# A change to a kernel

A Trainium2 kernel in raw Bass. Each change is traced through the code before it is run; then its result is given, and at the end why.

## The inputs

From the reference program:

~~~python
D_MODEL = 1024
BATCH = 1
SEQ = 512
DEPTH = 1
GRID_W = 64
CTX_LEN = 256
GLA_HEADS = 4
GLA_DK = 64
GLA_DV = 128
GLA_WIDTH = GLA_HEADS * GLA_DV
GATE_RANK = 16
GATE_NORMALIZER = 16.0
CHUNK = 64
POOL_WINDOWS = (2, 4, 8, 16)
POOL_GROUP = 128
POOL_WIDTH = POOL_GROUP * len(POOL_WINDOWS)
MIX_WIDTH = GLA_WIDTH + POOL_WIDTH
Q_COLS = GLA_HEADS * GLA_DK
K_COLS = GLA_HEADS * GLA_DK
V_COLS = GLA_WIDTH
G_COLS = GLA_WIDTH
A_COLS = 2 * GATE_RANK
P_COLS = POOL_WIDTH
OFF_K = Q_COLS
OFF_V = OFF_K + K_COLS
OFF_G = OFF_V + V_COLS
OFF_A = OFF_G + G_COLS
OFF_P = OFF_A + A_COLS
IN_COLS = OFF_P + P_COLS
N_GROUPS = 4
EXPERTS_PER_GROUP = 8
N_EXPERTS = N_GROUPS * EXPERTS_PER_GROUP
TOP_K_INNER = 2
D_EXPERT = 256
EPS = 1e-6
DEPTH_2 = 2
N_A_LAYERS = DEPTH_2 // 2
N_B_LAYERS = DEPTH_2 - N_A_LAYERS
GDN_HEADS = 8
GDN_DK = 128
GDN_DV = 128
GDN_KDIM = GDN_HEADS * GDN_DK
GDN_VDIM = GDN_HEADS * GDN_DV
QKV_DIM = 2 * GDN_KDIM + GDN_VDIM
CONV_WIDTH = 4
SB_HEADS = 8
def setup_inputs(seed=0):
    out = dict(first_inputs(seed))
    for name, value in second_inputs(seed + 1).items():
        if name != "x":
            out[name + "_2"] = value
    return out
def setup_inputs(seed=0):
    import zlib
    import numpy as np
    out = dict(_drawn_inputs(seed))
    spreads = {}
    factors = {'attn_norm_2': 5.377,
     'ffn_norm_2': 5.193,
     'gdn_o_gain_2': 8.0,
     'kv_norm_2': 23.134,
     'k_gain_2': 22.888,
     'sb_q_gain_2': 26.708}
    for name, (base, spread) in spreads.items():
        noise = np.random.default_rng([zlib.crc32(name.encode()), seed]).standard_normal(out[name].shape)
        drawn = base * np.exp(spread * noise) if base else spread * noise
        out[name] = __import__('jax').numpy.asarray(drawn.astype(out[name].dtype))
    for name, factor in factors.items():
        out[name] = (out[name] * factor).astype(out[name].dtype)
    return out
~~~

## The kernel

This version passes the check below. Parts that the changes do not touch are left out, as marked.

~~~python
from contextlib import ExitStack
import numpy as np
import concourse.bass as bass
from concourse import mybir
F32 = mybir.dt.float32
U8 = mybir.dt.uint8
ALU = mybir.AluOpType
ACT = mybir.ActivationFunctionType
AX = mybir.AxisListType
P = 128
D = 1024
KT = D // P
# ... lines 13 to 25 left out
LEVELS = 6
# ... lines 27 to 39 left out
TABLES = Cols([("ident", P), ("ones", P), ("incl", P), ("strict", P), ("after", P),
               ("glaf", P), ("glab", P), ("level", P * (LEVELS + 1)), ("rank", 8), ("resetg", TA), ("resetd", T),
# ... lines 42 to 46 left out
def tables():
# ... lines 48 to 57 left out
    lv = t[:, TABLES["level"]].reshape(P, LEVELS + 1, P)
    for n in range(LEVELS + 1):
        s = 1 << n
        lv[:, n] = (j // (2 * s) == i // (2 * s)) & (j % (2 * s) < s) & (i % (2 * s) >= s)
    t[:, TABLES["level"]] = lv.reshape(P, -1)
# ... lines 63 to 74 left out
def program(nc, xT, ctxT, stream, small, params, heads8, wdec, table, outT):
    with ExitStack() as ctx:
# ... lines 77 to 116 left out
                    src = flat(stream[bass.ds(i * SLOTS + b, 1)].rearrange("a p n -> p a n"))
                sp.dma_start(ring[:, s, :], src).then_inc(block_in[s], 16)
            while issued[0] < SLOTS and issued[0] < upto_block:
                one(issued[0])
                issued[0] += 1
            turns = (upto_block - issued[0]) // SLOTS
            if turns > 1:
                with sp.Fori(0, turns) as i:
                    for j in range(SLOTS):
                        one(issued[0] + j, i)
                issued[0] += turns * SLOTS
            while issued[0] < upto_block:
                one(issued[0])
                issued[0] += 1
        def block_here(pe, b, later=None):
            v = 16 * (b // SLOTS + 1)
            pe.wait_ge(block_in[b % SLOTS], v if later is None else later * 16 + v)
            return ring[:, b % SLOTS, :]
        def dense_tile(pe, w, act, out):
# ... lines 136 to 141 stand in the diff
        x_in = sem("x_in")
        hctx = sb("hctx", [P, KT, CTX])
        hand = ExitStack()
        cs = sb("cs", [P, 8, 2], on=hand)
        cs_ready = sem("cs_ready")
        mod_ready = sem("mod_ready")
        with nc.Block() as block:
            @block.scalar
            def _(act):
                act.dma_start(par[:, :], params).then_inc(small_in, 16)
                act.dma_start(sml[:, :], small).then_inc(small_in, 16)
                act.dma_start(tab[:, :], table).then_inc(small_in, 16)
                act.dma_start(ab8[:, :], heads8).then_inc(small_in, 16)
                act.dma_start(res[:, :, :], xT.rearrange("(k p) t -> p k t", p=P)).then_inc(x_in, 16)
                act.dma_start(hctx[:, :, :], ctxT.rearrange("(k p) t -> p k t", p=P)).then_inc(x_in, 16)
                act.wait_ge(small_in, 64)
                act.activation(cs[:, :, :], par[:, PARAMS["cvec"]].rearrange("p (k c) -> p k c", c=2),
                               ACT.Silu).then_inc(cs_ready, 1)
            @block.sync
            def _(sp):
                load_blocks(sp, STREAM["k"].start + SLOTS)
            @block.tensor
# ... lines 164 to 170 stand in the diff
                            m = pe.matmul(ps[:, 0, 2 * j:2 * j + 2], w[:, k * P:(k + 1) * P], cs[:, k, :],
                                          start=k == 0, stop=k == KT - 1)
                        m.then_inc(blocks_done, 1)
# ... lines 174 to 179 stand in the diff
                                     ps[:, 0, 0:16].rearrange("p (n c) -> p n c", c=2),
                                     par[:, bass.ds(i * 8, 8)].unsqueeze(2).to_broadcast([P, 8, 2]),
                                     ALU.add).then_inc(mod_ready, 1)
        hand.close()
        def norm(name, src, dst, gain, shift=None, n=T, first_wait=None):
            with ExitStack() as st:
                sq = sb(name + "_sq", [P, KT, n], on=st)
                rs = sb(name + "_rs", [P, n], on=st)
                squared, summed, root, scaled = (sem(name + s) for s in ("_squared", "_summed", "_root", "_scaled"))
                with nc.Block() as block:
                    @block.scalar
                    def _(act):
                        if first_wait:
                            act.wait_ge(*first_wait)
                        for k in range(KT):
                            act.activation(sq[:, k, :], src[:, k, :], ACT.Square).then_inc(squared, 1)
                        act.wait_ge(root, 1)
                        act.activation(rs[:, :], rs[:, :], ACT.Sqrt).then_inc(root, 1)
                        if shift is not None:
# ... lines 199 to 202 left out
                    def _(pe):
                        for k in range(KT):
                            pe.wait_ge(squared, k + 1)
                            m = pe.matmul(ps[:, 0, 0:n], ones, sq[:, k, :], start=k == 0, stop=k == KT - 1)
                        m.then_inc(summed, 1)
                    @block.vector
                    def _(ve):
                        ve.wait_ge(summed, 1)
# ... lines 211 to 214 left out
                        ve.wait_ge(squared, KT)
# ... lines 216 to 317 left out
        with nc.Block() as block:
# ... lines 319 to 351 left out
            def _(ve):
# ... lines 353 to 358 left out
                for dp in range(4):
                    pair, back = dp % 2, dp // 2
# ... lines 361 to 377 left out
                    for h in range(2):
                        r = slice(64 * h, 64 * h + 64)
                        step(ve.tensor_tensor(qbm[r, dp, h, :], qT[r, pair, :], e1[r, :], ALU.mult))
                    step(ve.tensor_tensor(kb[:, dp, :], kT[:, pair, 0:T], e2, ALU.mult))
                    step(ve.tensor_tensor(kst[:, dp, :], kT[:, pair, :], lg[:, :], ALU.mult))
# ... lines 383 to 386 left out
        with nc.Block() as block:
            @block.tensor
            def _(pe):
                for s in range(STEPS):
# ... lines 391 to 399 left out
                    for pair in range(2):
                        if s >= 2:
                            pe.wait_ge(ds_used, 8 * (s - 2) + 4 * pair + 4)
                        for d in range(2):
                            c = chunk_of(d, s)
                            m = pe.matmul(ps[:, 2 + u + 2 * pair, d * 256:d * 256 + 256],
                                          kstT[:, u, 2 * d + pair, c % 2, :],
                                          vtok[:, c // 2, pair * 256:pair * 256 + 256], start=True, stop=True)
# ... lines 408 to 421 left out
            def _(ve):
                for s in range(STEPS):
                    for pair in range(2):
                        ve.wait_ge(ds_done, 2 * s + pair + 1)
                        if s:
                            ve.wait_ge(ds_used, 8 * (s - 1) + 4 * pair + 4)
                        for d in range(2):
                            dp = 2 * d + pair
                            c = chunk_of(d, s)
                            for h in range(2):
                                r = slice(64 * h, 64 * h + 64)
                                o = d * 256 + h * P
                                ve.scalar_tensor_tensor(SS[r, dp, s + 1, :], SS[r, dp, s, :], tot[r, dp, c:c + 1],
                                                        ps[r, 2 + s % 2 + 2 * pair, o:o + P],
# ... lines 436 to 440 left out
        sc_zero, sc_done, sc_kept, o_done, o_kept = (sem(n) for n in ("sc_zero", "sc_done", "sc_kept", "o_done", "o_kept"))
        with nc.Block() as block:
# ... lines 443 to 446 left out
            def _(pe):
                for t in range(TT):
# ... lines 449 to 458 left out
                    if t >= 2:
                        pe.wait_ge(o_kept, t - 1)
# ... lines 461 to 474 left out
                    m.then_inc(o_done, 1)
            @block.vector
            def _(ve):
# ... lines 478 to 480 left out
                for t in range(TT):
                    if t >= 2:
                        ve.wait_ge(o_done, t - 1)
# ... lines 484 to 490 left out
            def _(act):
                for t in range(TT):
                    act.wait_ge(o_done, t + 1)
                    act.activation(oT[:, :, t * P:(t + 1) * P],
                                   ps[:, 4 + t % 2, :].rearrange("p (h i) -> p h i", h=4), ACT.Copy).then_inc(o_kept, 1)
# ... lines 496 to 671 left out
        silu_done, act_ready, out_done, acc_done, acc_zero = (
            sem(n) for n in ("silu_done", "act_ready", "out_done", "acc_done", "acc_zero"))
        with nc.Block() as block:
# ... lines 675 to 678 left out
            def _(pe):
                with pe.Fori(0, NEXP // 4) as i:
                    for u in range(4):
# ... lines 682 to 687 left out
                        for n in range(8):
                            t, half = n // 2, n % 2
                            pe.wait_ge(acc_done, e * 8 + n + 1)
# ... lines 691 to 701 left out
                        for f in range(2):
                            act.wait_ge(blocks_done, i * 24 + BE + 6 * u + 2 * f + 1)
                            act.wait_ge(act_ready, i * 8 + 2 * u + f + 1)
                            act.activation(sg[:, f, :], ps[:, 2 * f, :], ACT.Silu).then_inc(silu_done, 1)
            @block.vector
            def _(ve):
                ve.sem_inc(act_ready, 2)
                ve.sem_inc(acc_done, 4)
                ve.memset(acc, 0.0).then_inc(acc_zero, 1)
                ve.wait_ge(acc_zero, 1)
                with ve.Fori(0, NEXP // 4) as i:
                    for u in range(4):
                        for f in range(2):
                            ve.wait_ge(silu_done, i * 8 + 2 * u + f + 1)
                            ve.wait_ge(blocks_done, i * 24 + BE + 6 * u + 2 * f + 2)
                            ve.tensor_tensor(hid[:, f, :], sg[:, f, :], ps[:, 2 * f + 1, :], ALU.mult).then_inc(act_ready, 1)
                        for n in range(8):
                            t, half = n // 2, n % 2
                            if n < 7:
# ... lines 721 to 727 stand in the diff
        y_done, y_added = sem("y_done"), sem("y_added")
        with nc.Block() as block:
            @block.tensor
            def _(pe):
                for k in range(KT):
                    for t in range(TT):
                        m = pe.transpose(ps[:, k, t * P:(t + 1) * P],
                                         acc[:, t, k // 4, (k % 4) * P:(k % 4 + 1) * P], ident)
                    m.then_inc(y_done, 1)
            @block.vector
            def _(ve):
                for k in range(KT):
                    ve.wait_ge(y_done, k + 1)
                    ve.scalar_tensor_tensor(res[:, k, :], ps[:, k, :], mod[:, 40 + k, 0:1], res[:, k, :],
                                            ALU.mult, ALU.add).then_inc(y_added, 1)
        moe.close()
        norm("fin", res, res, lambda k: col("final", k))
        retire()
        norm("gn", res, hn, lambda k: col("attn", k))
# ... lines 747 to 799 left out
                step(ve.nop())
                ve.wait_ge(ab_act, 6)
                step(ve.tensor_tensor(rows[:, 2, :], rows[:, 1, :], rows[:, 3, :], ALU.mult))
                ve.wait_ge(ab_tr, 1)
                ve.tensor_copy(gcols[:, :, :, :].rearrange("p a t h -> p (a t h)"), ps[:, 2, 0:96]).then_inc(ab_cols, 1)
        st = gdn.enter_context(ExitStack())
        cin = sb("cin", [P, 2, 3, T + 3], on=st)
        cv = sb("cv", [P, 2, 3, T], on=st)
        sq = hctx[:, :, :].rearrange("p (u j b) t -> p u j (b t)", u=2, j=2)
        rs = sb("g_rs", [P, 2, 2, T], on=st)
        BG = STREAM["gdn"].start
        cin_zero = sem("cin_zero")
        (copied, gated_z, conv_step, conved, silued, squared, summed, mean_read, rooted, qk_step, qk_done) = (
            [sem(f"g_{n}{u}") for u in range(2)] for n in
            ("copied", "gated_z", "conv_step", "conved", "silued", "squared", "summed", "mean_read", "rooted",
             "qk_step", "qk_done"))
        with nc.Block() as block:
            @block.sync
            def _(sp):
# ... lines 819 to 824 stand in the diff
                with pe.Fori(0, HEADS // 2) as i:
# ... lines 826 to 840 stand in the diff
                with act.Fori(0, HEADS // 2) as i:
# ... lines 842 to 865 stand in the diff
                ve.wait_ge(cin_zero, 1)
# ... lines 867 to 896 stand in the diff
        st.close()
        def tiles(x):
            return x.rearrange("p (n i) -> p n i", n=TT)
        def every_tile(mask):
            return mask.unsqueeze(1).to_broadcast([P, TT, P])
        KD = sb("KD", [P, HEADS, T], on=gdn)
        AT = hn
        st = gdn.enter_context(ExitStack())
        rowm = hctx[:, :, :].rearrange("p (u a b) t -> p u a (b t)", u=2, a=2)
        dm, aT_, bmT, mm_, tn, tT = (sb(f"inv_{n}", [P, 2, T], on=st) for n in ("dm", "aT", "bmT", "m", "t", "tT"))
        ks = sb("ks", [P, 2, T], on=st)
        vs = sml[:, 0:2 * T].rearrange("p (u t) -> p u t", u=2)
        names = ("staged", "rowed", "spread", "diff", "expd", "exprow", "paired", "dve", "qdec", "t_tr", "kv_tr",
                 "t_copy", "kv_ready", "masked", "m_done", "m_copy", "xy_done", "updated", "fin_done", "fin_kept")
        S = {n: [sem(f"i_{n}{u}") for u in range(2)] for n in names}
        with nc.Block() as block:
            @block.scalar
            def _(act):
# ... lines 915 to 921 stand in the diff
                    for u in range(2):
                        act.wait_ge(S["diff"][u], i * 2 + 2)
# ... lines 924 to 952 stand in the diff
            @block.vector
            def _(ve):
                with ve.Fori(0, HEADS // 2) as i:
                    heads = [bass.ds(i * 2 + u, 1) for u in range(2)]
                    def bycol(a, u):
                        return gcols[:, a, :, heads[u]].to_broadcast([P, TT, P])
                    for u in range(2):
                        for a in range(2):
# ... lines 961 to 982 stand in the diff
                            elif step == 3:
                                ins = ve.tensor_tensor(aT_[:, u, :], ps[:, 4 * u + 1, :], aT_[:, u, :], ALU.mult)
                            elif step == 4:
                                ins = ve.tensor_tensor(aT_[:, u, :], ps[:, 4 * u + 2, :], aT_[:, u, :], ALU.mult)
                            elif step == 5:
                                m0 = TABLES.at["level"][0]
                                ins = ve.tensor_tensor(t, at, every_tile(tab[:, m0:m0 + P]), ALU.mult)
# ... lines 990 to 1002 stand in the diff
                                         ).then_inc(S["kv_ready"][u], 1)
                        ve.tensor_tensor(tiles(ks[:, u, :]), ktok, bycol(2, u), ALU.mult).then_inc(S["kv_ready"][u], 1)
# ... lines 1005 to 1018 stand in the diff
            @block.tensor
            def _(pe):
                def four(out, lhsT, rhs):
                    for n in range(TT):
                        c = slice(n * P, (n + 1) * P)
                        m = pe.matmul(out[:, c], lhsT[:, c], rhs[:, c], start=True, stop=True)
                    return m
                with pe.Fori(0, HEADS // 2) as i:
# ... lines 1027 to 1040 stand in the diff
                            m = pe.matmul(B[u][3][:, n * P:(n + 1) * P], ks[:, u, n * P:(n + 1) * P], flat(q),
# ... lines 1042 to 1053 stand in the diff
                            m = pe.transpose(B[u][1][:, c], vs[:, u, c], ident)
# ... lines 1055 to 1072 stand in the diff
        retire()
        st = gdn.enter_context(ExitStack())
        St = sb("St", [P, HEADS, P], on=st)
        vn = sb("vn", [P, HEADS, P], on=st)
        s_zero, ws_done, vn_done, so_done, sd_done, o_kept2 = (
            [sem(f"{n}{g}") for g in range(2)] for n in ("s_zero", "ws_done", "vn_done", "so_done", "sd_done", "o_kept2"))
        s_next = [sem(f"s_next{g}") for g in range(2)]
        with nc.Block() as block:
            @block.tensor
            def _(pe):
                for n in range(TT):
                    c = slice(n * P, (n + 1) * P)
                    for g in range(2):
                        pe.wait_ge(s_next[g], 2 * n + 1)
                        for h in range(4):
                            m = pe.matmul(ps[:, g, h * P:(h + 1) * P], K[:, 4 * g + h, c], St[:, 4 * g + h, :],
                                          start=True, stop=True)
                        m.then_inc(ws_done[g], 1)
                    for g in range(2):
                        pe.wait_ge(vn_done[g], n + 1)
# ... lines 1093 to 1168 left out
        def feed_forward(layer):
            norm(f"fn{layer}", res, hn, lambda k: col("ffn", 8 * layer + k))
            with ExitStack() as st:
# ... lines 1172 to 1177 left out
                with nc.Block() as block:
# ... lines 1179 to 1212 left out
                    def _(ve):
                        ve.sem_inc(act_ready, 4)
# ... lines 1215 to 1238 left out
        def heads_normed(name, src, dst, gain, first_block):
            squared, summed, mean_read, rooted, step, done = (
                sem(f"{name}_{n}") for n in ("squared", "summed", "mean_read", "rooted", "step", "done"))
            with nc.Block() as block:
# ... lines 1243 to 1246 left out
                def _(pe):
                    for q in (0, 4):
# ... lines 1249 to 1252 left out
                        for h in range(q, q + 4):
                            pe.wait_ge(squared, h + 1)
                            if q:
                                pe.wait_ge(mean_read, h - 3)
                            pe.matmul(ps[:, 4 + h % 4, :], ones, sq[:, h, :], start=True, stop=True).then_inc(summed, 1)
                @block.scalar
                def _(act):
                    for q in (0, 4):
                        for h in range(q, q + 4):
                            act.wait_ge(blocks_done, first_block + h + 1)
                            act.activation(sq[:, h, :], ps[:, h % 4, :], ACT.Square).then_inc(squared, 1)
                        for h in range(q, q + 4):
                            act.wait_ge(mean_read, h + 1)
                            act.activation(rs[:, h, :], rs[:, h, :], ACT.Sqrt).then_inc(rooted, 1)
                @block.vector
                def _(ve):
                    for q in (0, 4):
                        for h in range(q, q + 4):
                            ve.wait_ge(summed, h + 1)
                            ve.tensor_scalar(rs[:, h, :], ps[:, 4 + h % 4, :], 1.0 / P, EPS, ALU.mult, ALU.add
                                             ).then_inc(mean_read, 1)
                        for h in range(q, q + 4):
                            ve.wait_ge(rooted, h + 1)
                            ve.reciprocal(rs[:, h, :], rs[:, h, :]).then_inc(step, 1)
                            ve.wait_ge(step, h + 1)
                            ve.wait_ge(squared, h + 1)
# ... lines 1279 to 1298 left out
                act.wait_ge(blocks_done, BV2 + KT)
                for n in range(8):
                    act.activation(mix[:, n, :], ps[:, n, :], ACT.Copy).then_inc(v_kept, 1)
        heads_normed("qh", hn, Q, col("qgain"), STREAM["sbq"].start)
        st.close()
        WIDTH = [T - a * P for a in range(TT)]
        OFF = [sum(WIDTH[:a]) for a in range(TT)]
        PACKED = sum(WIDTH)
        scale = float(P) ** -0.5
        st = sbt.enter_context(ExitStack())
        ks = sb("a_ks", [P, 2, T], on=st)
        vs = sb("a_vs", [P, 2, TT, P], on=st)
        lo, sp_, ln = (sb(f"a_{n}", [P, 2, PACKED], on=st) for n in ("lo", "sp", "ln"))
        names = ("staged", "z_done", "abs_done", "ln_done", "z_read", "summed", "fail_ready", "rest_done", "log_a",
                 "exp_done", "att_ready", "o_done", "o_kept")
        A = {n: [sem(f"a_{n}{u}") for u in range(2)] for n in names}
        with nc.Block() as block:
            @block.scalar
            def _(act):
# ... lines 1318 to 1355 stand in the diff
            @block.vector
# ... lines 1357 to 1377 stand in the diff
                                             ).then_inc(A["log_a"][u], 1)
            @block.tensor
            def _(pe):
# ... lines 1381 to 1394 stand in the diff
                                              tab[:, TABLES["after"]] if a == b else ones,
                                              sp_[:, u, OFF[b]:OFF[b] + WIDTH[b]], start=a == b, stop=a == b,
# ... lines 1397 to 1403 stand in the diff
                        m.then_inc(A["o_done"][u], 1)
        st.close()
        project_out("sbout", Q, STREAM["sbout"].start, None, STREAM["gu1"].start + SLOTS)
        sbt.close()
        feed_forward(1)
        stored = sem("stored")
        with nc.Block() as block:
            @block.sync
            def _(sp):
                sp.dma_start(outT.rearrange("(k p) t -> p k t", p=P), res[:, :, :]).then_inc(stored, 16)
                sp.wait_ge(stored, 16)
def kernel(**inputs):
    import concourse.bacc as bacc
    from concourse.bass_utils import run_bass_kernel_spmd
    a = {k: np.asarray(v) for k, v in inputs.items()}
    def by_tile(w):
        return w.reshape(KT, P, -1, P).transpose(2, 1, 0, 3).reshape(-1, P, 1024)
    def by_row(w):
        return w.reshape(-1, P, 1024)
# ... lines 1423 to 1463 left out
~~~

## The check

Each version is built for the chip and then run in the instruction-level simulator with its race detector on. The run must end, and the outputs must be finite and agree with the reference within bounds. A version can fail by a data race, a semaphore race, a deadlock, NaN or inf, wrong values, a read of memory that it has not written, or a refusal by the build. The simulator fills memory that was never written with NaN and refuses most reads of bytes that still belong to an earlier tile.

## Change 1, to the kernel above

~~~diff
--- before.py
+++ after.py
@@ -136,6 +136,10 @@
             for k in range(KT):
                 m = pe.matmul(out, w[:, k * P:(k + 1) * P], act[:, k, :], start=k == 0, stop=k == KT - 1)
             m.then_inc(blocks_done, 1)
+        def credit(pool, sems):
+            for pair in sems:
+                for s in pair:
+                    pool.sem_inc(s, 1)
         def apart(eng):
             eng.wait_ge(small_in, 64)
         small_in = kept_sem("small_in")
@@ -164,7 +168,7 @@
             def _(pe):
                 pe.wait_ge(cs_ready, 1)
                 with pe.Fori(0, 6) as i:
-                    pe.wait_ge(mod_ready, i)
+                    pe.wait_ge(mod_ready, i + 1)
                     for j in range(SLOTS):
                         w = block_here(pe, j, i)
                         for k in range(KT):
@@ -174,6 +178,7 @@
             @block.vector
             def _(ve):
                 ve.wait_ge(small_in, 64)
+                ve.sem_inc(mod_ready, 1)
                 with ve.Fori(0, 6) as i:
                     ve.wait_ge(blocks_done, i * SLOTS + SLOTS)
                     ve.tensor_tensor(mod[:, bass.ds(i * 8, 8), :],
@@ -721,7 +726,7 @@
                                 ve.wait_ge(out_done, i * 28 + 7 * u + n + 1)
                             else:
                                 ve.wait_ge(blocks_done, i * 24 + BE + 6 * u + 6)
-                            ve.wait_ge(acc_done, i * 32 + 8 * u + n + 4 - 7 if u or n >= 3 else i * 32)
+                            ve.wait_ge(acc_done, i * 32 + max(8 * u + n - 3, 1))
                             ve.scalar_tensor_tensor(acc[:, t, half, :], ps[:, 4 + n % 4, :],
                                                     flat(gates[:, t:t + 1, bass.ds(i * 4 + u, 1)].rearrange("p a n -> p n a")),
                                                     acc[:, t, half, :], ALU.mult, ALU.add).then_inc(acc_done, 1)
@@ -819,6 +824,8 @@
                 load_blocks(sp, STREAM["gdnout"].start + SLOTS)
             @block.gpsimd
             def _(pool):
+                credit(pool, (copied, gated_z, conv_step, conved, silued, squared, summed, mean_read, rooted, qk_step,
+                              qk_done))
                 pool.memset(cin[:, :, :, 0:3], 0.0).then_inc(cin_zero, 1)
             @block.tensor
             def _(pe):
@@ -826,15 +833,15 @@
                     for u in range(2):
                         for j in range(4):
                             if j < 2:
-                                pe.wait_ge(mean_read[u], i * 2)
+                                pe.wait_ge(mean_read[u], i * 2 + 1)
                             elif j == 2:
-                                pe.wait_ge(copied[u], i * 3)
+                                pe.wait_ge(copied[u], i * 3 + 1)
                             else:
-                                pe.wait_ge(gated_z[u], i)
+                                pe.wait_ge(gated_z[u], i + 1)
                             dense_tile(pe, block_here(pe, BG + 4 * u + j, i), hn, ps[:, 4 * u + j, :])
                     for u in range(2):
                         for j in range(2):
-                            pe.wait_ge(squared[u], i * 2 + j + 1)
+                            pe.wait_ge(squared[u], i * 2 + j + 2)
                             pe.matmul(ps[:, 4 * u + j, :], ones, sq[:, u, j, :], start=True, stop=True).then_inc(summed[u], 1)
             @block.scalar
             def _(act):
@@ -842,24 +849,24 @@
                     for u in range(2):
                         for j in range(3):
                             act.wait_ge(blocks_done, i * 8 + BG + 4 * u + j + 1)
-                            act.wait_ge(conved[u], i * 3)
+                            act.wait_ge(conved[u], i * 3 + 1)
                             act.activation(cin[:, u, j, 3:], ps[:, 4 * u + j, :], ACT.Copy).then_inc(copied[u], 1)
                         act.wait_ge(blocks_done, i * 8 + BG + 4 * u + 4)
                         apart(act)
                         act.activation(flat(Z[:, bass.ds(i * 2 + u, 1), :]), ps[:, 4 * u + 3, :], ACT.Silu).then_inc(gated_z[u], 1)
                     for u in range(2):
                         for j in range(3):
-                            act.wait_ge(conved[u], i * 3 + j + 1)
+                            act.wait_ge(conved[u], i * 3 + j + 2)
                             apart(act)
                             out = cv[:, u, j, :] if j < 2 else flat(V[:, bass.ds(i * 2 + u, 1), :])
                             act.activation(out, cv[:, u, j, :], ACT.Silu).then_inc(silued[u], 1)
                         for j in range(2):
-                            act.wait_ge(silued[u], i * 3 + j + 1)
-                            act.wait_ge(summed[u], i * 2)
+                            act.wait_ge(silued[u], i * 3 + j + 2)
+                            act.wait_ge(summed[u], i * 2 + 1)
                             act.activation(sq[:, u, j, :], cv[:, u, j, :], ACT.Square).then_inc(squared[u], 1)
                     for u in range(2):
                         for j in range(2):
-                            act.wait_ge(mean_read[u], i * 2 + j + 1)
+                            act.wait_ge(mean_read[u], i * 2 + j + 2)
                             act.activation(rs[:, u, j, :], rs[:, u, j, :], ACT.Sqrt).then_inc(rooted[u], 1)
             @block.vector
             def _(ve):
@@ -867,30 +874,30 @@
                 with ve.Fori(0, HEADS // 2) as i:
                     for u in range(2):
                         for j in range(3):
-                            ve.wait_ge(copied[u], i * 3 + j + 1)
+                            ve.wait_ge(copied[u], i * 3 + j + 2)
                             if j == 2:
-                                ve.wait_ge(silued[u], i * 3)
+                                ve.wait_ge(silued[u], i * 3 + 1)
                             else:
-                                ve.wait_ge(squared[u], i * 2)
+                                ve.wait_ge(squared[u], i * 2 + 1)
                             for w in range(4):
                                 tap = par[:, bass.ds((i * 2 + u) * 4 + PARAMS.at["conv"][0] + 32 * j + w, 1)]
                                 if w == 0:
                                     ins = ve.tensor_scalar(cv[:, u, j, :], cin[:, u, j, 0:T], tap, None, ALU.mult)
                                 else:
-                                    ve.wait_ge(conv_step[u], i * 9 + 3 * j + w)
+                                    ve.wait_ge(conv_step[u], i * 9 + 3 * j + w + 1)
                                     ins = ve.scalar_tensor_tensor(cv[:, u, j, :], cin[:, u, j, w:w + T], tap,
                                                                   cv[:, u, j, :], ALU.mult, ALU.add)
                                 ins.then_inc(conv_step[u] if w < 3 else conved[u], 1)
                     for u in range(2):
                         for j in range(2):
-                            ve.wait_ge(summed[u], i * 2 + j + 1)
-                            ve.wait_ge(qk_done[u], i * 2)
+                            ve.wait_ge(summed[u], i * 2 + j + 2)
+                            ve.wait_ge(qk_done[u], i * 2 + 1)
                             ve.tensor_scalar(rs[:, u, j, :], ps[:, 4 * u + j, :], EPS, None, ALU.add).then_inc(mean_read[u], 1)
                     for u in range(2):
                         for j in range(2):
-                            ve.wait_ge(rooted[u], i * 2 + j + 1)
+                            ve.wait_ge(rooted[u], i * 2 + j + 2)
                             ve.reciprocal(rs[:, u, j, :], rs[:, u, j, :]).then_inc(qk_step[u], 1)
-                            ve.wait_ge(qk_step[u], i * 2 + j + 1)
+                            ve.wait_ge(qk_step[u], i * 2 + j + 2)
                             ve.scalar_tensor_tensor(flat((Q, K)[j][:, bass.ds(i * 2 + u, 1), :]), cv[:, u, j, :],
                                                     (P ** -0.5, 1.0)[j], rs[:, u, j, :], ALU.mult, ALU.mult
                                                     ).then_inc(qk_done[u], 1)
@@ -915,7 +922,7 @@
                 with act.Fori(0, HEADS // 2) as i:
                     heads = [bass.ds(i * 2 + u, 1) for u in range(2)]
                     for u in range(2):
-                        act.wait_ge(S["fin_done"][u], i)
+                        act.wait_ge(S["fin_done"][u], i + 1)
                         apart(act)
                         act.activation(ks[:, u, :], flat(K[:, heads[u], :]), ACT.Copy).then_inc(S["staged"][u], 1)
                         act.activation(vs[:, u, :], flat(V[:, heads[u], :]), ACT.Copy).then_inc(S["staged"][u], 1)
@@ -924,29 +931,30 @@
                         act.activation(mm_[:, u, :], ps[:, 4 * u, :], ACT.Exp).then_inc(S["exprow"][u], 1)
                         act.activation(dm[:, u, :], dm[:, u, :], ACT.Exp).then_inc(S["expd"][u], 1)
                     for u in range(2):
-                        act.wait_ge(S["t_tr"][u], i + 1)
+                        act.wait_ge(S["t_tr"][u], i + 2)
                         act.activation(tn[:, u, :], ps[:, 4 * u + 2, :], ACT.Copy).then_inc(S["t_copy"][u], 1)
                     for lv in range(1, LEVELS + 1):
                         for u in range(2):
-                            act.wait_ge(S["m_done"][u], i * LEVELS + lv)
+                            act.wait_ge(S["m_done"][u], i * LEVELS + lv + 1)
                             if lv == 1:
-                                act.wait_ge(S["qdec"][u], i + 1)
+                                act.wait_ge(S["qdec"][u], i + 2)
                             act.activation(mm_[:, u, :], ps[:, 4 * u + 2, :], ACT.Copy).then_inc(S["m_copy"][u], 1)
             @block.gpsimd
             def _(pool):
+                credit(pool, S.values())
                 with pool.Fori(0, HEADS // 2) as i:
                     heads = [bass.ds(i * 2 + u, 1) for u in range(2)]
                     for u in range(2):
-                        pool.wait_ge(S["exprow"][u], i + 1)
-                        pool.wait_ge(S["paired"][u], i + 1)
+                        pool.wait_ge(S["exprow"][u], i + 2)
+                        pool.wait_ge(S["paired"][u], i + 2)
                         apart(pool)
                         q = flat(Q[:, heads[u], :])
                         pool.tensor_tensor(q, q, mm_[:, u, :], ALU.mult).then_inc(S["qdec"][u], 1)
                     for lv in range(1, LEVELS + 1):
                         for u in range(2):
                             if lv == 1:
-                                pool.wait_ge(S["dve"][u], i * 8 + 8)
-                            pool.wait_ge(S["m_done"][u], i * LEVELS + lv - 1)
+                                pool.wait_ge(S["dve"][u], i * 8 + 8 + 1)
+                            pool.wait_ge(S["m_done"][u], i * LEVELS + lv - 1 + 1)
                             m0 = TABLES.at["level"][0] + lv * P
                             pool.tensor_tensor(tiles(bmT[:, u, :]), tiles(aT_[:, u, :]),
                                                every_tile(tab[:, m0:m0 + P]), ALU.mult).then_inc(S["masked"][u], 1)
@@ -961,22 +969,22 @@
                             ve.tensor_scalar(rowm[0:8, u, a, :], rows[:, a, :], tab[0:8, heads[u]], None,
                                              ALU.mult).then_inc(S["rowed"][u], 1)
                     for u in range(2):
-                        ve.wait_ge(S["spread"][u], i + 1)
+                        ve.wait_ge(S["spread"][u], i + 2)
                         ve.tensor_tensor(tiles(dm[:, u, :]), tiles(ps[:, 4 * u, :]), bycol(0, u), ALU.subtract
                                          ).then_inc(S["diff"][u], 1)
                     for u in range(2):
-                        ve.wait_ge(S["diff"][u], i * 2 + 1)
+                        ve.wait_ge(S["diff"][u], i * 2 + 2)
                         ve.tensor_scalar(dm[:, u, :], dm[:, u, :], 0.0, None, ALU.min).then_inc(S["diff"][u], 1)
                     for step in range(8):
                         for u in range(2):
                             d, at, t = tiles(dm[:, u, :]), tiles(aT_[:, u, :]), tiles(tT[:, u, :])
                             if step:
-                                ve.wait_ge(S["dve"][u], i * 8 + step)
+                                ve.wait_ge(S["dve"][u], i * 8 + step + 1)
                             if step == 0:
-                                ve.wait_ge(S["expd"][u], i + 1)
+                                ve.wait_ge(S["expd"][u], i + 2)
                                 ins = ve.tensor_tensor(d, d, every_tile(tab[:, TABLES["incl"]]), ALU.mult)
                             elif step == 1:
-                                ve.wait_ge(S["paired"][u], i + 1)
+                                ve.wait_ge(S["paired"][u], i + 2)
                                 ins = ve.tensor_tensor(flat(AT[:, heads[u], :]), ps[:, 4 * u + 3, :], dm[:, u, :], ALU.mult)
                             elif step == 2:
                                 ins = ve.tensor_tensor(at, d, every_tile(tab[:, TABLES["strict"]]), ALU.mult)
@@ -990,13 +998,13 @@
                             elif step == 6:
                                 ins = ve.tensor_tensor(t, every_tile(ident), t, ALU.subtract)
                             else:
-                                ve.wait_ge(S["exprow"][u], i + 1)
+                                ve.wait_ge(S["exprow"][u], i + 2)
                                 apart(ve)
                                 ins = ve.tensor_copy(egl[:, heads[u], :].rearrange("p a n -> p n a"),
                                                      tiles(mm_[:, u, :])[:, :, P - 1:P])
                             ins.then_inc(S["dve"][u], 1)
                     for u in range(2):
-                        ve.wait_ge(S["kv_tr"][u], i + 1)
+                        ve.wait_ge(S["kv_tr"][u], i + 2)
                         ktok, vtok_ = tiles(ps[:, 4 * u, :]), tiles(ps[:, 4 * u + 1, :])
                         ve.tensor_tensor(flat(KD[:, heads[u], :]).rearrange("p (n i) -> p n i", n=TT), ktok,
                                          tiles(dm[:, u, :])[:, :, P - 1:P].to_broadcast([P, TT, P]), ALU.mult
@@ -1005,14 +1013,14 @@
                         ve.tensor_tensor(tiles(vs[:, u, :]), vtok_, bycol(1, u), ALU.mult).then_inc(S["kv_ready"][u], 1)
                     for lv in range(1, LEVELS + 1):
                         for u in range(2):
-                            ve.wait_ge(S["xy_done"][u], i * LEVELS + lv)
+                            ve.wait_ge(S["xy_done"][u], i * LEVELS + lv + 1)
                             ve.tensor_tensor(tT[:, u, :], tT[:, u, :], ps[:, 4 * u + 2, :], ALU.subtract
                                              ).then_inc(S["updated"][u], 1)
                             if lv < LEVELS:
                                 ve.tensor_tensor(tn[:, u, :], tn[:, u, :], ps[:, 4 * u + 3, :], ALU.subtract
                                                  ).then_inc(S["updated"][u], 1)
                     for u in range(2):
-                        ve.wait_ge(S["fin_done"][u], i + 1)
+                        ve.wait_ge(S["fin_done"][u], i + 2)
                         for n, keep in enumerate((V, K)):
                             ve.tensor_scalar(flat(keep[:, heads[u], :]), ps[:, 4 * u + n, :], 1.0, None, ALU.mult
                                              ).then_inc(S["fin_kept"][u], 1)
@@ -1027,14 +1035,14 @@
                     heads = [bass.ds(i * 2 + u, 1) for u in range(2)]
                     B = [[ps[:, 4 * u + n, :] for n in range(4)] for u in range(2)]
                     for u in range(2):
-                        pe.wait_ge(S["rowed"][u], i * 2 + 2)
-                        pe.wait_ge(S["fin_kept"][u], i * 2)
+                        pe.wait_ge(S["rowed"][u], i * 2 + 2 + 1)
+                        pe.wait_ge(S["fin_kept"][u], i * 2 + 1)
                         for a in range(2):
                             m = pe.matmul(B[u][a], tab[0:8, TABLES["ones"]], rowm[0:8, u, a, :], start=True, stop=True)
                         m.then_inc(S["spread"][u], 1)
                     for u in range(2):
-                        pe.wait_ge(S["staged"][u], i * 2 + 2)
-                        pe.wait_ge(S["updated"][u], i * (2 * LEVELS - 1))
+                        pe.wait_ge(S["staged"][u], i * 2 + 2 + 1)
+                        pe.wait_ge(S["updated"][u], i * (2 * LEVELS - 1) + 1)
                         four(B[u][2], ks[:, u, :], ks[:, u, :])
                         for n in range(TT):
                             q = Q[:, heads[u], n * P:(n + 1) * P]
@@ -1042,12 +1050,12 @@
                                           start=True, stop=True)
                         m.then_inc(S["paired"][u], 1)
                     for u in range(2):
-                        pe.wait_ge(S["dve"][u], i * 8 + 7)
+                        pe.wait_ge(S["dve"][u], i * 8 + 7 + 1)
                         for n in range(TT):
                             c = slice(n * P, (n + 1) * P)
                             m = pe.transpose(B[u][2][:, c], tT[:, u, c], ident)
                         m.then_inc(S["t_tr"][u], 1)
-                        pe.wait_ge(S["exprow"][u], i + 1)
+                        pe.wait_ge(S["exprow"][u], i + 2)
                         for n in range(TT):
                             c = slice(n * P, (n + 1) * P)
                             pe.transpose(B[u][0][:, c], ks[:, u, c], ident)
@@ -1055,18 +1063,18 @@
                         m.then_inc(S["kv_tr"][u], 1)
                     for lv in range(1, LEVELS + 1):
                         for u in range(2):
-                            pe.wait_ge(S["masked"][u], i * LEVELS + lv)
-                            pe.wait_ge(S["t_copy"][u], i + 1)
-                            pe.wait_ge(S["updated"][u], i * (2 * LEVELS - 1) + 2 * (lv - 1))
+                            pe.wait_ge(S["masked"][u], i * LEVELS + lv + 1)
+                            pe.wait_ge(S["t_copy"][u], i + 2)
+                            pe.wait_ge(S["updated"][u], i * (2 * LEVELS - 1) + 2 * (lv - 1) + 1)
                             four(B[u][2], bmT[:, u, :], tn[:, u, :]).then_inc(S["m_done"][u], 1)
                         for u in range(2):
-                            pe.wait_ge(S["m_copy"][u], i * LEVELS + lv)
+                            pe.wait_ge(S["m_copy"][u], i * LEVELS + lv + 1)
                             if lv < LEVELS:
                                 four(B[u][3], tT[:, u, :], mm_[:, u, :])
                             four(B[u][2], mm_[:, u, :], tT[:, u, :]).then_inc(S["xy_done"][u], 1)
                     for u in range(2):
-                        pe.wait_ge(S["updated"][u], i * (2 * LEVELS - 1) + 2 * LEVELS - 1)
-                        pe.wait_ge(S["kv_ready"][u], i * 3 + 3)
+                        pe.wait_ge(S["updated"][u], i * (2 * LEVELS - 1) + 2 * LEVELS - 1 + 1)
+                        pe.wait_ge(S["kv_ready"][u], i * 3 + 3 + 1)
                         four(B[u][0], tT[:, u, :], vs[:, u, :])
                         four(B[u][1], ks[:, u, :], tT[:, u, :]).then_inc(S["fin_done"][u], 1)
         st.close()
@@ -1318,38 +1326,39 @@
                 with act.Fori(0, HEADS // 2) as i:
                     heads = [bass.ds(i * 2 + u, 1) for u in range(2)]
                     for u in range(2):
-                        act.wait_ge(A["o_done"][u], i)
+                        act.wait_ge(A["o_done"][u], i + 1)
                         apart(act)
                         act.activation(ks[:, u, :], flat(K[:, heads[u], :]), ACT.Copy).then_inc(A["staged"][u], 1)
                         act.activation(vs[:, u, :, :], V[:, :, heads[u], :].rearrange("p t a d -> p t (a d)"), ACT.Copy
                                        ).then_inc(A["staged"][u], 1)
                     for u in range(2):
-                        act.wait_ge(A["z_done"][u], i + 1)
+                        act.wait_ge(A["z_done"][u], i + 2)
                         for a in range(TT):
                             act.activation(ln[:, u, OFF[a]:OFF[a] + WIDTH[a]], ps[:, 4 * u + a, 0:WIDTH[a]], ACT.Abs,
                                            scale=scale).then_inc(A["abs_done"][u], 1)
                     for u in range(2):
-                        act.wait_ge(A["abs_done"][u], i * 4 + 4)
+                        act.wait_ge(A["abs_done"][u], i * 4 + 4 + 1)
                         act.activation(ln[:, u, :], ln[:, u, :], ACT.Exp, scale=-1.0).then_inc(A["ln_done"][u], 1)
-                        act.wait_ge(A["ln_done"][u], i * 2 + 1)
+                        act.wait_ge(A["ln_done"][u], i * 2 + 2)
                         act.activation(ln[:, u, :], ln[:, u, :], ACT.Ln, bias=1.0).then_inc(A["ln_done"][u], 1)
                     for u in range(2):
-                        act.wait_ge(A["log_a"][u], i * 4 + 4)
+                        act.wait_ge(A["log_a"][u], i * 4 + 4 + 1)
                         act.activation(lo[:, u, :], lo[:, u, :], ACT.Exp).then_inc(A["exp_done"][u], 1)
                     for u in range(2):
-                        act.wait_ge(A["o_done"][u], i + 1)
+                        act.wait_ge(A["o_done"][u], i + 2)
                         apart(act)
                         act.activation(flat(Q[:, heads[u], :]), ps[:, 4 * u, :], ACT.Copy).then_inc(A["o_kept"][u], 1)
             @block.gpsimd
             def _(pool):
+                credit(pool, A.values())
                 with pool.Fori(0, HEADS // 2) as i:
                     for u in range(2):
-                        pool.wait_ge(A["summed"][u], i * 2 + 2)
+                        pool.wait_ge(A["summed"][u], i * 2 + 2 + 1)
                         for a in range(TT):
                             d = sp_[:, u, OFF[a]:OFF[a] + P]
                             pool.tensor_tensor(d, d, tab[:, TABLES["strict"]], ALU.mult).then_inc(A["fail_ready"][u], 1)
                     for u in range(2):
-                        pool.wait_ge(A["exp_done"][u], i + 1)
+                        pool.wait_ge(A["exp_done"][u], i + 2)
                         for a in range(TT):
                             d = lo[:, u, OFF[a]:OFF[a] + P]
                             pool.tensor_tensor(d, d, tab[:, TABLES["strict"]], ALU.mult).then_inc(A["att_ready"][u], 1)
@@ -1357,21 +1366,21 @@
             def _(ve):
                 with ve.Fori(0, HEADS // 2) as i:
                     for u in range(2):
-                        ve.wait_ge(A["o_done"][u], i)
+                        ve.wait_ge(A["o_done"][u], i + 1)
                         for a in range(TT):
                             c = slice(OFF[a], OFF[a] + WIDTH[a])
                             z = ps[:, 4 * u + a, 0:WIDTH[a]]
-                            ve.wait_ge(A["abs_done"][u], i * 4 + a + 1)
+                            ve.wait_ge(A["abs_done"][u], i * 4 + a + 2)
                             ve.tensor_scalar(lo[:, u, c], z, scale, 0.0, ALU.mult, ALU.min).then_inc(A["z_read"][u], 1)
                             ve.tensor_scalar(sp_[:, u, c], z, scale, 0.0, ALU.mult, ALU.max).then_inc(A["z_read"][u], 1)
                     for u in range(2):
-                        ve.wait_ge(A["z_read"][u], i * 8 + 8)
-                        ve.wait_ge(A["ln_done"][u], i * 2 + 2)
+                        ve.wait_ge(A["z_read"][u], i * 8 + 8 + 1)
+                        ve.wait_ge(A["ln_done"][u], i * 2 + 2 + 1)
                         ve.tensor_tensor(sp_[:, u, :], sp_[:, u, :], ln[:, u, :], ALU.add).then_inc(A["summed"][u], 1)
                         ve.tensor_tensor(lo[:, u, :], lo[:, u, :], ln[:, u, :], ALU.subtract).then_inc(A["summed"][u], 1)
                     for u in range(2):
-                        ve.wait_ge(A["summed"][u], i * 2 + 2)
-                        ve.wait_ge(A["rest_done"][u], i + 1)
+                        ve.wait_ge(A["summed"][u], i * 2 + 2 + 1)
+                        ve.wait_ge(A["rest_done"][u], i + 2)
                         for a in range(TT):
                             c = slice(OFF[a], OFF[a] + WIDTH[a])
                             ve.tensor_tensor(lo[:, u, c], lo[:, u, c], ps[:, 4 * u + a, 0:WIDTH[a]], ALU.subtract
@@ -1381,14 +1390,14 @@
                 with pe.Fori(0, HEADS // 2) as i:
                     heads = [bass.ds(i * 2 + u, 1) for u in range(2)]
                     for u in range(2):
-                        pe.wait_ge(A["staged"][u], i * 2 + 2)
-                        pe.wait_ge(A["o_kept"][u], i)
+                        pe.wait_ge(A["staged"][u], i * 2 + 2 + 1)
+                        pe.wait_ge(A["o_kept"][u], i + 1)
                         for a in range(TT):
                             m = pe.matmul(ps[:, 4 * u + a, 0:WIDTH[a]], ks[:, u, a * P:(a + 1) * P],
                                           flat(Q[:, heads[u], a * P:T]), start=True, stop=True)
                         m.then_inc(A["z_done"][u], 1)
                     for u in range(2):
-                        pe.wait_ge(A["fail_ready"][u], i * 4 + 4)
+                        pe.wait_ge(A["fail_ready"][u], i * 4 + 4 + 1)
                         for a in range(TT):
                             for b in range(a, TT):
                                 m = pe.matmul(ps[:, 4 * u + a, (b - a) * P:WIDTH[a]],
@@ -1397,7 +1406,7 @@
                                               skip_group_check=a != b)
                         m.then_inc(A["rest_done"][u], 1)
                     for u in range(2):
-                        pe.wait_ge(A["att_ready"][u], i * 4 + 4)
+                        pe.wait_ge(A["att_ready"][u], i * 4 + 4 + 1)
                         for a in range(TT):
                             m = pe.matmul(ps[:, 4 * u, a * P:T], vs[:, u, a, :], lo[:, u, OFF[a]:OFF[a] + WIDTH[a]],
                                           start=a == 0, stop=a == 0, skip_group_check=a != 0)
~~~

### Trace

1. Hunks in diff order.
- 136: adds `credit(pool, sems)`, one `sem_inc` of 1 per semaphore of each pair.
- 164, 174: `mod_ready` starts at 1 by a VectorE `sem_inc`; the TensorE wait becomes `i + 1`.
- 721: the `acc_done` wait becomes `i * 32 + max(8 * u + n - 3, 1)`.
- 819 to 867: credits for eleven gdn pairs; waits raised by 1; `cin`, `cv`, `rs`, `sq`, all eight banks.
- 915 to 1055: credits for every pair in `S`; waits raised by 1; `dm`, `mm_`, `aT_`, `tT`, `tn`, `ks`, `vs`, banks 4u to 4u+3.
- 1318 to 1397: credits for every pair in `A`; waits raised by 1; `ln`, `lo`, `sp_`, `ks`, `vs`.

2. `mod_ready`. VectorE performs `ve.sem_inc(mod_ready, 1)` after `small_in`, then one increment per trip. TensorE at i=0 waits for 1, at i=3 for 4 (credit plus three trips), at i=5 for 6. Each requires bank 0 to have been read by trip i-1. VectorE waits on `small_in` first, which depends only on DMAs. No cycle arises; both increments come from one engine.

3. `acc_done`. It starts at 4 by `ve.sem_inc(acc_done, 4)` on the same engine. The previous write to the same `acc` slice is eight operations back, so the value needed is 32i + 8u + n - 3. For i=0, u=0, n=0..3 the new wait is 1, met by the 4. At u=1, n=0 it is 5, which is the first result. At i=1, u=0, n=0 it is 33 where 29 would suffice; the value reached after trip 0 is 36. At i=1, n=4 it is 33, exact. Stricter but never beyond what VectorE has already issued, so it closes.

4. The gdn block: can an engine increment a credited semaphore before its credit, so that another increment meets a wait? The credit order is `copied`, `gated_z`, `conv_step`, `conved`, ..., `qk_done`, then `memset(...).then_inc(cin_zero, 1)`.
- VectorE starts with `ve.wait_ge(cin_zero, 1)`, behind all credits.
- ScalarE's first `copied[0]` increment follows `act.wait_ge(conved[u], i * 3 + 1)`. At i=0 only the credit can give `conved[0]` = 1, since VectorE's own increments need `copied` at 2. `copied` and `gated_z` are credited before `conved`.
- TensorE's first tiles wait for `mean_read` = 1, which is credited after `copied` and `gated_z`. Its `summed` increments follow `squared` = 2, which follows VectorE work.
This ordering holds.

5. The gdn values. `conved` gets three per trip: at i=0, j=0 the post-convolution wait is 2, credit plus one; at i=3, j=2 it is 13 = 1 + 9 + 3. `conv_step` gets nine per trip: the wait for j=0, w=1 is 2, the last at i=3, j=2, w=3 is 27+6+3+1 = 37, and the total is 1+36 = 37. `squared`, `summed`, `mean_read`, `rooted`, `qk_step` get two per trip: waits 2 and 3 in trip 0, 8 and 9 in trip 3. All match, and each wait of the block on a credited semaphore appears among the changed lines.

6. The `S` block, start. Credits run `staged`, `rowed`, ..., `fin_done`, `fin_kept`. ScalarE waits `fin_done` = 1 before touching `staged`. TensorE waits `fin_kept[0]` = 1 before its first `spread`, so nearly all credits precede it. VectorE's `rowed` increments have no prior wait in the printed lines: line 961 follows directly on the loops. Can `rowed` mislead? TensorE waits `i * 2 + 2 + 1` = 3 in trip 0, and the only increments available are one credit and two from VectorE, because VectorE's trip 1 lies behind TensorE's `spread`. The value 3 needs all three in any order. Values are sound.

7. `diff` in the `S` block. `names` contains `"diff"`, so `credit(pool, S.values())` raises it to 1. VectorE per trip:
`ve.tensor_tensor(tiles(dm[:, u, :]), ...ALU.subtract).then_inc(S["diff"][u], 1)`, then `ve.wait_ge(S["diff"][u], i * 2 + 2)`, then `ve.tensor_scalar(dm[:, u, :], dm[:, u, :], 0.0, None, ALU.min).then_inc(S["diff"][u], 1)`.
Trip 0: 1 by credit, 2 after the subtract, 3 after the min. Trip 2: 5 at entry, 6 after the subtract, 7 after the min. Trip 3 ends at 9.
Who else waits on it? ScalarE, line 923: `act.wait_ge(S["diff"][u], i * 2 + 2)`. The hunk at 915 covers lines 915 to 921, and the next begins at 924 with the `mm_` Exp. Line 923 is therefore not altered.

8. Does the stale 2 matter? Formerly 2 meant both the subtract and the min were complete. With the credit, 2 means only the subtract. ScalarE then runs `mm_` Exp from `ps[:, 4 * u, :]` and `act.activation(dm[:, u, :], dm[:, u, :], ACT.Exp)`, in place on the bytes that VectorE's min reads and writes. VectorE's own wait before the min is also 2, so both engines are released by the same increment.
Is there another order? ScalarE's Exp on `dm` waits on nothing else between; its `mm_` Exp ahead delays it but is no ordering. VectorE's min does not wait for `expd` or `exprow`; `expd` is waited on only later, at step 0. The architecture page of the Trainium skill says that engines run in parallel and synchronize only through semaphores, and that unsynced access to the same memory is a hazard. So the min write and the Exp read and write of `dm[:, u, :]` are unordered, for both u, in every trip. This is a data race in SBUF, already at i=0, u=0.

9. Could this wait be called a semaphore race instead? The credit of `diff` precedes TensorE's `spread` through `fin_kept`, and VectorE's subtract waits for `spread` = 2. The wait for 2 is met exactly by the subtract's increment every time, so the semaphore side is definite; what is missing is the order on `dm`.

10. The remaining `S` waits. `dve`: step k waits 8i + k + 1, TensorE 8i + 8 after step 6, the pool 8i + 9 after step 7; exact. `updated` has eleven per trip: for lv=1 the wait 11i + 1, at the end 11i + 12; exact. `m_done`, `masked`, `m_copy`, `xy_done`, `kv_ready`, `staged` shift by 1 consistently. Only `diff` on ScalarE is left.

11. The `A` block. ScalarE and VectorE both wait `o_done` = 1 first, and that credit comes after those of every other name but `o_kept`. TensorE waits `staged` = 3, whose two increments follow `o_done`, and `o_kept` = 1. `abs_done` four per trip: VectorE 4i + a + 2, ScalarE 4i + 5; `z_read` 8i + 9; `log_a`, `fail_ready`, `att_ready` 4i + 5. All agree.

12. Weighing. The credits of gdn and `A` are ordered and consistent; `rowed` needs its total. The certain fault is ScalarE's unshifted `diff` wait, met in the first trip of the inverse block, where Exp and min work on `dm` with nothing between. No deadlock follows, since that wait became easier. Wrong values could follow on some timings, but the detector should meet the unordered pair first. The forecast is a data race.

Verdict before the run: it fails with a data race (chance of passing: 3 in 100).

### Result

The version produced NaN or inf.

~~~text
NonfiniteError: dt.float32@inv_dm_set:[[1024, 128], [1, 512]]_acted has 11037 nonfinite elements, 16.84112548828125%
~~~

## Trying a fix

Steps 7 and 8 found it: the unshifted `diff` wait lets ScalarE's Exp start before VectorE's min. `inv_dm` is `dm`; the 11037 nonfinite elements are 16.84 percent of one `u` half, 128 by 512, fitting an overflowing Exp of unclamped differences.

~~~diff
--- before.py
+++ after.py
@@ -928,5 +928,5 @@
                         act.activation(vs[:, u, :], flat(V[:, heads[u], :]), ACT.Copy).then_inc(S["staged"][u], 1)
                     for u in range(2):
-                        act.wait_ge(S["diff"][u], i * 2 + 2)
+                        act.wait_ge(S["diff"][u], i * 2 + 3)
                         act.activation(mm_[:, u, :], ps[:, 4 * u, :], ACT.Exp).then_inc(S["exprow"][u], 1)
                         act.activation(dm[:, u, :], dm[:, u, :], ACT.Exp).then_inc(S["expd"][u], 1)
~~~

With the credit, `diff` reaches 2i + 3 only after the min of trip i, so both ScalarE Exps follow the clamp again. VectorE's min needs nothing from those Exps, so no cycle arises, and the last trip's wait of 9 equals the final count. The other printed waits on credited semaphores are already shifted. The remaining risk is a second fault in the later `A` block, which this failure could have hidden. Chance of passing: 91 in 100.

The patched version passed the check.

The pass confirms that the unshifted `diff` wait was the fault and that no later fault lay behind it in this check; the patched version was not run on a chip. The patch cures the fault: ScalarE again waits for the min. It gives up no part of the change, and no overlap that the kernel before the change had.

## Why change 1 failed

A credit of 1 moves every count that a wait stands for, so a wait left unraised is met one increment early. Before the change, the uncredited `i * 2 + 2` could be reached only after `ALU.min`, and that alone held Exp behind it. The rule comes from the code's counts and the Trainium skill's architecture page: only semaphores order engines. A chip could be harmed too, since nothing there holds Exp behind the min (not run).

The trace in hindsight. Steps 7 and 8 found the right line and the right pair. Step 12 went wrong: it said that "the detector should meet the unordered pair first", for which the trace gave no ground, and it granted only that "Wrong values could follow on some timings". It never asked what the min is for. `ve.tensor_scalar(dm[:, u, :], dm[:, u, :], 0.0, None, ALU.min)` clamps the differences before an Exp of the same bytes, so skipping it can feed positive arguments to Exp.

Step 8 is right that both waits are "released by the same increment", but it left out what VectorE still has queued ahead of the min. The subtract and the min stand in separate `for u in range(2)` loops, so the min for u=0 is queued behind the subtract for u=1. That can let ScalarE reach the unclamped data first, which makes overflow a strong candidate. The recounted waits of steps 5 and 10, such as `conv_step` 37 and `updated` 11i + 12, hold.

To carry over. When a semaphore is given an initial credit, recount every wait on it on every engine: unless the credit is meant to stand in for an operation that the wait counted, the wait must rise by the credit. Where one is missed, ask what value the skipped step would have kept out, here an unclamped argument to Exp, before naming how the failure appears.
